# A change to a kernel

A Trainium2 kernel in Tile. Each change is traced through the code before it is run; then its result is given, and at the end why.

## The inputs

From the reference program:

~~~python
D_MODEL = 1024
BATCH = 1
SEQ = 1024
DEPTH = 1
GRID_W = 64
CTX_LEN = 256
HEAD_DIM = 64
W_SC = D_MODEL // 4
W_NA = D_MODEL // 2
NA_HEADS = W_NA // HEAD_DIM
W_CF = D_MODEL // 4
D_MIX = W_SC + W_NA + W_CF
SC_K = 3
CF_K = 31
NA_ROWS = 8
NA_COLS = 16
NORM_EPS = 1e-6
LN_EPS = 1e-5
PROJ_SIZES = [W_SC] * 4 + [W_NA] * 4 + [W_CF] * 3
PROJ_SPLITS = [int(s) for s in np.cumsum(PROJ_SIZES)[:-1]]
D_PROJ = int(sum(PROJ_SIZES))
_first_inputs = first_inputs
_narrow_inputs = first_inputs
A_HEADS = 4
A_HEAD_DIM = 64
A_WIDTH = A_HEADS * A_HEAD_DIM
IDX_HEADS = 4
IDX_DIM = 64
TOPK_MAX = 256
B_GROUPS = 4
B_WIDTH = 256
B_GROUP_DIM = B_WIDTH // B_GROUPS
CHUNK = 128
C_HEADS = 4
C_HEAD_DIM = 32
C_V_DIM = 2 * C_HEAD_DIM
C_WIDTH = C_HEADS * C_V_DIM
N_BRANCH = 3
D_FF = 4 * D_MODEL
Q_BLOCK = 128
EPS = 1e-6
NEG = -1e30
N_IN = sum(IN_SIZES)
_first_inputs_2 = second_inputs
_narrow_inputs_2 = second_inputs
BRANCH_WIDTH = 512
ATTN_HEADS = 8
ATTN_KV_HEADS = 2
WINDOW = 128
def setup_inputs(seed=0):
    out = dict(first_inputs(seed))
    for name, value in second_inputs(seed + 1).items():
        if name != "x":
            out[name + "_2"] = value
    for name, value in third_inputs(seed + 2).items():
        if name != "x":
            out[name + "_3"] = value
    return out
def setup_inputs(seed=0):
    import zlib
    import numpy as np
    out = dict(_drawn_inputs(seed))
    spreads = {}
    factors = {'ctx': 8.0, 'c_ctx': 8.0, 'diff_lambda_2': 26.744, 'attn_sinks_3': 6.074, 'ssd_D_3': 7.962}
    for name, (base, spread) in spreads.items():
        noise = np.random.default_rng([zlib.crc32(name.encode()), seed]).standard_normal(out[name].shape)
        drawn = base * np.exp(spread * noise) if base else spread * noise
        out[name] = __import__('jax').numpy.asarray(drawn.astype(out[name].dtype))
    for name, factor in factors.items():
        out[name] = (out[name] * factor).astype(out[name].dtype)
    return out
~~~

## The kernel

This version passes the check below. Parts that the changes do not touch are left out, as marked.

~~~python
# ... lines 1 to 3 stand in the diff
import concourse.tile as tile
from concourse import mybir
F32 = mybir.dt.float32
F32R = mybir.dt.float32r
I32 = mybir.dt.int32
BF16 = mybir.dt.bfloat16
F16 = mybir.dt.float16
AF = mybir.ActivationFunctionType
OP = mybir.AluOpType
PSUM = bass.MemoryType.PSUM
X = mybir.AxisListType.X
T = 1024
D = 1024
H = 512
NEG = -1e30
NT = 37
LATER_CONV = 3000
LATER_TOPK = 6000
# ... lines 22 to 29 stand in the diff
    def __init__(self):
        self.parts, self.at, self.n = [], {}, 0
    def add(self, name, a):
        assert a.shape[0] == 128 and a.ndim == 2, (name, a.shape)
        self.at[name] = (self.n, a.shape[1])
        self.parts.append(a)
        self.n += a.shape[1]
    def vec(self, name, v):
        self.add(name, v.reshape(-1, 128).T)
    def array(self):
        return np.ascontiguousarray(np.concatenate(self.parts, axis=1))
def blocks(w, kt, cols):
    kk, nn = w.shape
    g = kk // (128 * kt)
    b = nn // cols
    a = w.reshape(g, kt, 128, b, cols).transpose(3, 0, 2, 1, 4)
    return np.ascontiguousarray(a.reshape(b * g, 128, kt * cols))
def mblocks(w, mt):
    kk, nn = w.shape
    kt = kk // 128
    b = nn // (128 * mt)
    a = w.reshape(kt, 128, b, mt, 128).transpose(2, 1, 3, 0, 4)
    return np.ascontiguousarray(a.reshape(b, 128, mt * kt * 128))
def const_pack():
    p = Pack()
    i = np.arange(128)
    f = np.float32
    p.add("ident", np.eye(128, dtype=f))
    p.add("ones2", (i[:, None] // 64 == np.arange(2)[None]).astype(f))
    p.add("ones", np.ones((128, 1), f))
    rel = i[:, None] + 128 - np.arange(256)[None]
# ... lines 61 to 91 left out
def lay_out(inp):
# ... lines 93 to 122 left out
    p.add("kn", rep(g["attn_k_norm_3"][0]))
# ... lines 124 to 169 left out
class Kernel:
    def __init__(self, ctx, tc, A, prm, row, cst):
# ... lines 172 to 178 left out
        self.ps = pool("ps", 3, space=PSUM)
        self.pt = pool("pt", 2, space=PSUM)
        self.po = pool("po", 1, space=PSUM)
        self.sp = None
        self.filler = None
# ... lines 184 to 190 left out
    def smalls(self):
        with self.tc.tile_pool(name=self.name("small"), bufs=1) as self.sp:
            yield
    @contextmanager
    def later(self, n):
        self.tc.cur_priority += n
        yield
# ... lines 198 to 201 left out
    def t(self, dt=F32, shape=(128, 1024), name="t"):
        return self.tp.tile(list(shape), dt, tag="t", name=self.name(name))
    def half(self, dt=F32, n=H, name="h"):
        return self.hp.tile([128, n], dt, tag="h", name=self.name(name))
    def small(self, n, dt=F32, name="s", tag=None, bufs=None):
        kw = {} if bufs is None else {"bufs": bufs}
# ... lines 208 to 227 left out
    def p(self, name, i=None, n=1):
        o, w = self.prm_at[name]
        return self.prm[:, o:o + w] if i is None else self.prm[:, o + i:o + i + n]
# ... lines 231 to 244 left out
    def in_order(self, ins):
        if self.last_load is not None:
# ... lines 247 to 253 left out
    def prefetch(self, *srcs):
        for src in srcs:
            if str(src) not in [key for key, _ in self.loaded]:
                self.loaded.append((str(src), self.load(src)))
# ... lines 258 to 269 left out
    def mm3_steps(self, ps, lh, ll, rh, rl, n):
        mm = self.nc.tensor.matmul
        for k in range(n):
            mm(ps, lh(k), rh(k), start=(k == 0), stop=False)
            mm(ps, ll(k), rh(k), start=False, stop=False)
            mm(ps, lh(k), rl(k), start=False, stop=(k == n - 1))
            yield
    def mm3(self, *args):
        for _ in self.mm3_steps(*args):
            pass
    def dense_steps(self, srcs, act, kt, epi, lead=0, halves=(0, 1), beside=None):
        mt = 8 // kt
        m0 = 0
        for i0 in ([0] if lead else []) + list(range(lead, len(srcs))):
            grp = range(0, lead) if (lead and i0 == 0) else [i0]
            ws = [self.weights(srcs[i]) for i in grp]
            self.prefetch(*srcs[grp[-1] + 1:grp[-1] + 1 + AHEAD])
            for i in grp:
                if beside is not None:
                    beside(i)
            for hf in halves:
                for j, (wh, wl) in enumerate(ws):
                    for m in range(mt):
                        ps = self.bank(self.acc)
                        sl = lambda w: (lambda k: w[:, (m * kt + k) * 128:(m * kt + k + 1) * 128])
                        yield from self.mm3_steps(ps, sl(wh), sl(wl), lambda k: act[k][hf][:, :H],
                                                  lambda k: act[k][hf][:, H:], kt)
                        epi(m0 + j * mt + m, hf, ps)
            m0 += mt * len(ws)
    def dense(self, *args, **kw):
        for _ in self.dense_steps(*args, **kw):
            pass
    def fill(self, n=1):
        for _ in range(n):
# ... lines 304 to 309 stand in the diff
            w = lambda i: (lambda k: ws[k // 4][i][:, (k % 4) * 256:(k % 4 + 1) * 256])
            for tt in range(ntok // 2):
                ps = self.bank(self.acc)
                for j in range(2):
                    tk = tt * 2 + j
                    self.mm3(ps[:, j * 256:(j + 1) * 256], lambda k: lhs(k, tk)[0], lambda k: lhs(k, tk)[1], w(0), w(1), 8)
                epi(g, tt, ps)
    def toks(self, act):
        def f(k, tk):
            a = act[k][tk // 4]
            o = (tk % 4) * 128
            return a[:, o:o + 128], a[:, H + o:H + o + 128]
        return f
    def acts(self, n, halves=(0, 1)):
        return [{hf: self.t(F32R, name="act") for hf in halves} for _ in range(n)]
    def split_into(self, slot, src, o=0, he="act", le="pool"):
        n = src.shape[1]
        self.split(src, slot[:, o:o + n], slot[:, H + o:H + o + n], he, le)
    def rsqrt(self, out, v, n):
        nc = self.nc
        y = self.small(n, name="rsy", tag=f"rsy{n}", bufs=2)
        a = self.small(n, name="rsa", tag=f"rsa{n}", bufs=2)
        nc.vector.tensor_scalar(y.bitcast(I32), v.bitcast(I32), 1, None, op0=OP.logical_shift_right)
        nc.vector.tensor_scalar(y.bitcast(I32), y.bitcast(I32), -1.0, 1597463007.0, op0=OP.mult, op1=OP.add)
        for i in range(3):
            nc.vector.tensor_tensor(a, y, v, OP.mult)
            nc.vector.scalar_tensor_tensor(a, a, -0.5, y, op0=OP.mult, op1=OP.mult)
            nc.vector.scalar_tensor_tensor(out if i == 2 else y, a, 1.5, y, op0=OP.add, op1=OP.mult)
    def colsum(self, cols, rhs=None):
        rhs = self.c("ones") if rhs is None else rhs
        w = rhs.shape[1]
        ps = self.bank(self.ps)
# ... lines 342 to 345 left out
    def rstd(self, cols, scale, eps, rhs=None):
        ps = self.colsum(cols, rhs)
        n = ps.shape[1]
        v = self.small(n, name="var", tag=f"var{n}", bufs=2)
        self.nc.vector.tensor_scalar(v, ps, scale, eps, op0=OP.mult, op1=OP.add)
# ... lines 351 to 354 left out
        ps = self.bank(pool or self.ps)
# ... lines 356 to 361 left out
    def silu2(self, out, src, tmp):
        nc = self.nc
        nc.scalar.activation(tmp, src, AF.Tanh, scale=0.5)
        nc.vector.scalar_tensor_tensor(out, tmp, 1.0, src, op0=OP.add, op1=OP.mult)
def pipeline(n, stages):
    for t in range(n + len(stages) - 1):
        for s, f in enumerate(stages):
            if f is not None and 0 <= t - s < n:
                f(t - s)
class SumSq:
    def __init__(self, k):
        self.k, self.a, self.slot = k, {}, None
    def add(self, key, src, scale=None):
        k = self.k
        sq = k.half(name="sq")
        if scale is None:
            k.nc.scalar.activation(sq, src, AF.Square)
        else:
            k.nc.scalar.activation(sq, src, AF.Square, scale=scale)
        if key in self.a:
            k.nc.vector.tensor_tensor(self.a[key], self.a[key], sq, OP.add)
        else:
            if self.slot is None:
# ... lines 385 to 387 left out
def hs(hf):
    return slice(hf * H, (hf + 1) * H)
def taps(s):
    return slice(max(0, -s), T - max(0, s)), slice(max(0, s), T + min(0, s))
def block1(k, x_out):
# ... lines 393 to 409 left out
    k.silu2(sc, cc, tt)
# ... lines 411 to 422 left out
    def mod_columns(part, rows):
        ps = k.bank(k.pt)
        for j in range(2):
            r = k.half(name="mrow")[:4]
# ... lines 427 to 446 left out
        r, _ = k.rstd(k.tiles4(ss.a[hf]), 1.0 / D, 1e-6)
# ... lines 448 to 464 left out
    W = A["w1"]
# ... lines 466 to 469 left out
    for f in range(2):
# ... lines 471 to 473 left out
        def epi(m, hf, ps, p=p, u=u, zg=zg):
            if m == 0:
                nc.scalar.activation(p[:, hs(hf)], ps, AF.Copy, scale=0.5)
            elif m == 1:
                t = k.half()
                nc.scalar.activation(t, ps, AF.Tanh, scale=0.5)
                nc.vector.scalar_tensor_tensor(u[:, hs(hf)], t, 1.0, p[:, hs(hf)],
                                               op0=OP.add, op1=OP.mult)
            else:
                t = k.half()
                k.silu2(zg[:, hs(hf)], ps, t)
        k.dense([W[20 + f], W[22 + f], W[24 + f]], act, 8, epi, lead=3 if f == 0 else 0)
        sg_cf.append(zg)
        up.append(u)
# ... lines 488 to 493 left out
    r, _ = k.rstd([[sq[i // 4][:, (i % 4) * 256 + tt * 128:(i % 4) * 256 + tt * 128 + 128] for i in range(8)]
                   for tt in range(2)], 1.0 / D, 1e-6)
    R = k.bcast(r)[:, :256]
    cact = []
    for i in range(2):
        hh, hl = k.t(F32R, name="ch"), k.t(F32R, name="cl")
        for j in range(4):
            m = i * 4 + j
            s = slice(j * 256, (j + 1) * 256)
            u = k.half(name="cu")[:, :256]
# ... lines 504 to 507 left out
            cact.append((hh[:, s], hl[:, s]))
    conv = []
    w0 = k.prm_at["conv_cf"][0]
    with k.later(LATER_CONV):
        for f in range(2):
# ... lines 513 to 519 left out
            conv.append(a)
    for f in range(2):
        zh = k.t(name="zh")
        u = k.t(name="su")
        sg = k.t(name="sg")
        def epi(m, hf, ps, f=f, zh=zh, u=u, sg=sg):
            if m == 0:
                nc.scalar.copy(zh[:, hs(hf)], ps)
            elif m == 1:
                nc.vector.tensor_tensor(u[:, hs(hf)], zh[:, hs(hf)], ps, OP.mult)
            elif m == 2:
                k.silu2(sg[:, hs(hf)], ps, k.half())
            else:
                nc.vector.scalar_tensor_tensor(sg[:, hs(hf)], sg[:, hs(hf)], 0.5, ps, op0=OP.mult, op1=OP.mult)
        k.dense([W[0 + f], W[4 + f], W[6 + f], W[2 + f]], act, 8, epi)
# ... lines 535 to 540 left out
        nc.vector.tensor_tensor(y[f], cv, sg, OP.mult)
    for hf in range(2):
# ... lines 543 to 552 left out
        r, _ = k.rstd([[sq[f][:, j * 128:(j + 1) * 128] for f in range(2)] for j in range(4)], 1.0 / 256, 1e-5)
        R = k.bcast(r)
        for f in range(2):
            nc.vector.scalar_tensor_tensor(conv[f][:, s], conv[f][:, s], k.p("ln_cf_g", f), R, op0=OP.mult, op1=OP.mult)
            nc.gpsimd.tensor_scalar(conv[f][:, s], conv[f][:, s], k.p("ln_cf_b", f), 0.0, op0=OP.add, op1=OP.add)
            k.silu2(conv[f][:, s], conv[f][:, s], up[f][:, s])
# ... lines 559 to 563 left out
    k.dense_tok([A["w1v"][i] for i in range(4)],
                lambda i, tk: [a[:, tk * 128:(tk + 1) * 128] for a in cact[i]], epi_vc, ntok=2)
    kk = [k.t(F32R, name="k") for _ in range(8)]
    kc2 = [k.half(F32R, name="kc") for _ in range(4)]
# ... lines 568 to 572 left out
    for m in range(4):
        wh, wl = k.weights(W[12 + m])
        sl = lambda w: (lambda i: w[:, i * 128:(i + 1) * 128])
        for hf in range(2):
# ... lines 577 to 580 left out
        ps = k.bank(k.acc)
# ... lines 582 to 585 left out
    def epi_v(g, tt, ps):
        st = k.half(name="vst")
        nc.scalar.copy(st, ps)
        nc.sync.dma_start(vd[2 * tt:2 * tt + 2, :, g * 256:(g + 1) * 256].rearrange("a p n -> p a n"),
                          st.rearrange("p (a n) -> p a n", a=2))
# ... lines 591 to 593 left out
    def epi_q(m, hf, ps):
        for c in range(2):
            o = qr[2 * hf + c].rearrange("p (cb m r c) -> p cb m r c", cb=2, m=4, r=8)[:, :, m]
            nc.scalar.activation(o, ps.rearrange("p (r cb c) -> p cb r c", r=8, cb=4)[:, 2 * c:2 * c + 2, ::-1, ::-1], AF.Copy, scale=0.125)
    rows2 = [k.bank(k.ps) for _ in range(2)]
    k.dense([W[8 + m] for m in range(4)], act, 8, epi_q, beside=lambda i: mod_rows(2, i, rows2))
    def g_dense(*ms, **kw):
        def epi_g(m, hf, ps):
            k.silu2(y[2 + ms[m]][:, hs(hf)], ps, k.half())
        k.dense([W[16 + m] for m in ms], act, 8, epi_g, **kw)
# ... lines 604 to 616 left out
    masks, qs, st = {}, {}, {}
    def na_load(i):
# ... lines 619 to 642 left out
        st[i] = dict(h=h, rh=rh, cb=cb, tile_i=tile_i, b=b, nr=nr, r0=NA_R0[rh], c0=NA_C0[cb], C=NA_C[cb], n=n)
    def na_scores(i):
        z = st[i]
        h, nr, r0, c0, C, n = (z[v] for v in ("h", "nr", "r0", "c0", "C", "n"))
        z["bm"] = k.half(n=512, name="bm")
# ... lines 648 to 655 left out
    def na_softmax(i):
        z = st[i]
# ... lines 658 to 670 left out
    def na_values(i):
        z = st.pop(i)
# ... lines 673 to 676 left out
        for s in range(3):
            w = min(4, nr - 4 * s) * C
            nc.tensor.transpose(pa[:w, s * 128:(s + 1) * 128], P[:, s * 4 * C:s * 4 * C + w], k.c("ident"))
            chunks.append((w, s, vr[cb, r0 // 4 + s][:w, h * 64:(h + 1) * 64]))
        for s in range(2):
            nc.tensor.transpose(pb[:, s * 128:(s + 1) * 128], P[:, n + s * 128:n + (s + 1) * 128], k.c("ident"))
            chunks.append((128, 4 + s, vc[:, s * 512 + h * 64:s * 512 + (h + 1) * 64]))
# ... lines 684 to 692 left out
        if hh == 0:
            na_o[0] = k.bank(k.po)[:, :128]
# ... lines 695 to 702 left out
    pipeline(64, [na_load, None, na_scores, na_softmax, na_values])
# ... lines 704 to 708 left out
    def load_x(m):
        x.append(k.t(name="x1"))
        k.in_order(nc.sync.dma_start(x[m], A["xT"][m]))
    def epi_o(hf):
        def f(m, _, ps):
            nc.vector.scalar_tensor_tensor(x[m][:, hs(hf)], ps, mod[:, 16 + m, 0:1], x[m][:, hs(hf)],
                                           op0=OP.mult, op1=OP.add)
            x_out(m, hf, x[m])
        return f
    for hf in range(2):
        k.dense([A["w1o"][m] for m in range(8)], ya, 8, epi_o(hf), halves=(hf,),
# ... lines 720 to 725 left out
class Renorm:
    def __init__(self, k, g1, g2=None, early=0):
# ... lines 728 to 731 left out
        if g2 is not None:
# ... lines 733 to 736 left out
    def add(self, m, hf, x):
        self.s1.add(hf, x[:, hs(hf)])
        if self.g2 is not None:
            self.s2.add(hf, x[:, hs(hf)], scale=self.g1[:, m:m + 1])
    def finish(self, hf, x):
        k, nc = self.k, self.k.nc
        if self.g2 is None:
# ... lines 744 to 755 left out
        if hf:
            for _ in range(self.n_early):
                self.early.append(k.t(name="early"))
# ... lines 759 to 765 left out
        if self.g2 is not None:
# ... lines 767 to 771 left out
    def __call__(self, m, hf, x):
        if m is None:
# ... lines 774 to 776 left out
def merge(k, act, gates, branch, y, kt, merged):
# ... lines 778 to 780 left out
    for m in range(8):
# ... lines 782 to 784 left out
        if first:
            merged.append(k.t(name="mg"))
        sl = lambda w, o=0: (lambda i: w[:, (o + i) * 128:(o + i + 1) * 128])
        for hf in range(2):
# ... lines 789 to 793 left out
            tg = k.half(name="tg")
            nc.scalar.activation(tg, ps, AF.Tanh, scale=0.5)
            if first:
                nc.vector.scalar_tensor_tensor(merged[m][:, hs(hf)], tg, 1.0, pu, op0=OP.add, op1=OP.mult)
            else:
                nc.vector.scalar_tensor_tensor(tg, tg, 1.0, pu, op0=OP.add, op1=OP.mult)
                nc.gpsimd.tensor_tensor(merged[m][:, hs(hf)], merged[m][:, hs(hf)], tg, OP.add)
def transposed(k, P, n, evac, put):
    nc = k.nc
    out = []
    for b0 in range(0, n // 128, 4):
        nb = min(4, n // 128 - b0)
        pt = k.bank(k.pt)
        for j in range(nb):
            nc.tensor.transpose(pt[:, j * 128:(j + 1) * 128], P[:, (b0 + j) * 128:(b0 + j + 1) * 128], k.c("ident"))
        PT = k.half(name="PT")
        if evac(b0 // 4) == "act":
            nc.scalar.copy(PT[:, :nb * 128], pt[:, :nb * 128])
        else:
            nc.vector.tensor_copy(PT[:, :nb * 128], pt[:, :nb * 128])
        out.append((b0, nb, PT))
    for b0, nb, PT in out:
        for j in range(nb):
            put(b0 + j, PT[:, j * 128:(j + 1) * 128])
def block2(k, act, xs, x_out):
    nc, A = k.nc, k.A
    W = A["w2"]
    dn = [k.dp.tile([2, 256, T], F32, name=n) for n in ("dq", "dk")]
    def epi_c(m, hf, ps):
        f, side = divmod(m, 2)
        h, l = k.half(F32R, name="ch"), k.half(F32R, name="cl")
        nc.scalar.copy(h, ps)
# ... lines 826 to 832 stand in the diff
    k.dense_tok([A["w2v"][2 + i] for i in range(2)], k.toks(act), epi_cv)
    val = lambda v, tk, h: v[tk // 4][:, (tk % 4) * 256 + h * 64:(tk % 4) * 256 + (h + 1) * 64]
    k.load_rows()
    causalr = k.small(128, F32R, name="causalr")
    nc.vector.tensor_copy(causalr, k.r("causal"))
    lt = k.small(4, name="lam")
    junk = k.small(32, name="junk")
    lq = k.r("lam")
    for j in range(2):
        nc.vector.tensor_tensor_reduce(junk, lq[:, 64 * j:64 * j + 32], lq[:, 64 * j + 32:64 * j + 64], 1.0, 0.0,
                                       op0=OP.mult, op1=OP.add, accum_out=lt[:, j:j + 1])
    nc.scalar.activation(lt[:, 0:2], lt[:, 0:2], AF.Exp)
    nc.vector.scalar_tensor_tensor(lt[:, 2:3], lt[:, 1:2], 0.2, lt[:, 0:1], op0=OP.subtract, op1=OP.subtract)
    yc = [k.t(name="yc") for _ in range(2)]
    stack, st = {}, {}
    SC = 32 ** -0.5
    def d_load(n):
        h, i = divmod(n, 8)
        if i == 0:
            for cm in range(2):
                for side in range(2):
                    a = stack[h, cm, side] = k.t(F32R, name="stack")
                    src = dn[side]
                    row = (2 * h + cm) * 32
                    dup, part = [0, 2], [256 * T, 2]
                    o = [[T, 32], [1, T]]
                    for j in range(2):
                        nc.sync.dma_start(a[j * 64:(j + 1) * 64].bitcast(F32),
                                          bass.AP(tensor=src.tensor, offset=src.offset + row * T + (j * 256 * T if side else 0),
                                                  ap=[dup if side else part] + o))
    def d_scores(n):
        h, i = divmod(n, 8)
        w = (i + 1) * 128
        z = st[n] = dict(S=[])
        for cm in range(2):
            q, kk = stack[h, cm, 0], stack[h, cm, 1]
            k.fill(D_FILL)
            for c in range((w + H - 1) // H):
# ... lines 871 to 876 left out
                z["S"].append((cm, c, m, ps))
    def d_softmax(n):
        h, i = divmod(n, 8)
        w = (i + 1) * 128
        z = st[n]
        nch = len(z["S"]) // 2
        s = k.small(16, name="dst", tag="dst", bufs=4)
        E = z["E"] = [k.t(name="e") for _ in range(2)]
        for cm in range(2):
# ... lines 886 to 893 left out
            for c in range(nch):
                _, _, m, ps = z["S"][cm * nch + c]
                nc.scalar.activation(E[cm][:, c * H:c * H + m], ps[:, :m], AF.Exp, bias=s[:, 12 + cm:13 + cm], scale=SC,
# ... lines 897 to 903 left out
    def d_values(n):
# ... lines 905 to 907 left out
        o = k.bank(k.po)[r, :128]
        def put(c, pt):
            nc.tensor.matmul(o, val(cv, c, h), pt, start=(c == 0), stop=(c == i))
        transposed(k, st.pop(n)["E"][0], (i + 1) * 128, lambda b: "act", put)
        nc.scalar.copy(yc[pr][r, i * 128:(i + 1) * 128], o)
    iq, ikw = [], []
    def i_steps(m):
        if m == 2:
            ikw.append(k.t(name="ikw"))
        else:
            iq.extend(k.t(F32R, name="iq") for _ in range(2))
        def epi(_, hf, ps):
            if m == 2:
                nc.scalar.copy(ikw[0][:, hs(hf)], ps)
                return
            for hh in range(2):
                r, o = slice(hh * 64, hh * 64 + 64), slice(64 - hh * 64, 128 - hh * 64)
                a = iq[2 * m + hh][:, hs(hf)]
                nc.scalar.copy(a[r], ps[r])
                nc.vector.tensor_tensor(a[o], ps[r], a[r].bitcast(F32), OP.subtract)
        yield from k.dense_steps([W[m]], act, 8, epi)
    ikhl, ikts = [], []
    iw = k.small(32, name="iw")
    def i_keys():
        ikt = k.half(name="ikt")
        ikts.append(ikt)
        mv = k.small(16, name="mv")
        st = k.small(48, name="st")
        for b in range(2):
            pt = k.bank(k.pt)
            for j in range(4):
                t0 = (b * 4 + j) * 128
                nc.tensor.transpose(pt[:, j * 128:(j + 1) * 128], ikw[0][:, t0:t0 + 128], k.c("ident"))
            v = pt.rearrange("p (j n) -> p j n", j=4)
            nc.vector.tensor_copy(ikt[:, b * 256:(b + 1) * 256].rearrange("p (j n) -> p j n", j=4), v[:, :, :64])
            nc.vector.tensor_scalar(iw[:, b * 16:(b + 1) * 16].rearrange("p (j n) -> p j n", j=4), v[:, :, 64:68], 0.5, None,
                                    op0=OP.mult)
        for j in range(8):
            nc.vector.bn_stats(st[:, 6 * j:6 * j + 6], ikt[:, 64 * j:64 * j + 64])
            nc.vector.bn_aggr(mv[:, 2 * j:2 * j + 2], st[:, 6 * j:6 * j + 6])
        var = k.small(8, name="ivar")
        nc.vector.tensor_scalar(var, mv.rearrange("p (j v) -> p j v", v=2)[:, :, 1], 1e-6, None, op0=OP.add)
        rs = k.small(8, name="irs")
        k.rsqrt(rs, var, 8)
        for j in range(8):
            nc.vector.tensor_scalar(ikt[:, 64 * j:64 * j + 64], ikt[:, 64 * j:64 * j + 64], mv[:, 2 * j:2 * j + 1], rs[:, j:j + 1],
                                    op0=OP.subtract, op1=OP.mult)
        i3 = ikt.rearrange("p (j n) -> p j n", j=8)
        nc.vector.tensor_tensor(i3, i3, k.r("ikg").unsqueeze(1).to_broadcast([128, 8, 64]), OP.mult)
        nc.vector.tensor_tensor(i3, i3, k.r("ikb").unsqueeze(1).to_broadcast([128, 8, 64]), OP.add)
    def i_split():
        ikt = ikts[0]
        ikh, ikl = (k.t(F32R, name=n) for n in ("ikh", "ikl"))
        ikhl.extend((ikh, ikl))
        for b in range(2):
            pt = k.bank(k.pt)
            for j in range(4):
                nc.tensor.transpose(pt[:64, j * 128:(j + 1) * 128], ikt[:, (b * 4 + j) * 64:(b * 4 + j + 1) * 64], k.c("ident"))
            for r in (slice(0, 64), slice(64, 128)):
# ... lines 967 to 972 stand in the diff
                i_keys()
            elif m == 0:
                i_split()
# ... lines 976 to 985 stand in the diff
    head_norm(k, yc, g08, 1.0 / 64, lambda pr, hf, u: k.split_into(ycs[pr][hf], u))
    uu, vv = ([k.t(name=n) for _ in range(2)] for n in ("uu", "vv"))
    def epi_uv(m, hf, ps):
        a = k.half(name="ge")
        nc.scalar.activation(a, ps, AF.Square)
        nc.vector.tensor_scalar(a, a, 0.044715, 1.0, op0=OP.mult, op1=OP.add)
        nc.vector.tensor_tensor(a, a, ps, OP.mult)
        nc.scalar.activation(a, a, AF.Tanh, scale=0.7978845608028654)
        nc.vector.scalar_tensor_tensor((uu, vv)[m // 2][m % 2][:, hs(hf)], a, 1.0, ps, op0=OP.add, op1=OP.mult)
    k.dense([W[11 + i] for i in range(4)], act, 8, epi_uv)
    ws = k.half(name="ws")
    w3 = ws.rearrange("p (g t) -> p g t", g=4)
    nc.gpsimd.tensor_tensor(w3, k.r("sguw").rearrange("p (g t) -> p g t", g=4),
                            k.c("tri").unsqueeze(1).to_broadcast([128, 4, 128]), OP.mult)
    vn = [k.t(name="vn") for _ in range(2)]
    mv = k.small(16, name="smv", tag="s16")
    st = k.small(48, name="sst", tag="s48")
    for tt in range(4):
        pt = k.bank(k.pt)
        for j in range(2):
            for f in range(2):
                t0 = (tt * 2 + j) * 128
                nc.tensor.transpose(pt[:, j * 256 + f * 128:j * 256 + (f + 1) * 128], vv[f][:, t0:t0 + 128], k.c("ident"))
        nc.scalar.activation(vn[tt // 2][:, hs(tt % 2)], pt, AF.Copy, scale=0.5)
    for j in range(8):
        nc.vector.bn_stats(st[:, 6 * j:6 * j + 6], vn[j // 4][:, (j % 4) * 256:(j % 4 + 1) * 256])
        nc.vector.bn_aggr(mv[:, 2 * j:2 * j + 2], st[:, 6 * j:6 * j + 6])
    var = k.small(8, name="svar", tag="s8")
    nc.vector.tensor_scalar(var, mv.rearrange("p (j v) -> p j v", v=2)[:, :, 1], 1e-6, None, op0=OP.add)
    rs = k.small(8, name="srs", tag="s8")
    k.rsqrt(rs, var, 8)
# ... lines 1017 to 1024 left out
    for i in range(2, 8):
        w = (i + 1) * 128
        s = score[i] = score[2][:, 384:1024] if i == 4 else k.half(name="score") if i == 3 else k.t(name="score")
        for c0 in range(0, w, H):
            n = min(H, w - c0)
            for h in range(4):
# ... lines 1031 to 1033 left out
                rl = k.half(name="rl")
                nc.scalar.activation(rl[:, :n], ps[:, :n], AF.Relu, scale=0.125)
# ... lines 1036 to 1040 left out
        nc.gpsimd.affine_select(s[:, w - 128:w], s[:, w - 128:w], pattern=[[-1, 128]], compare_op=OP.is_ge, fill=-3e38,
                                base=0, channel_multiplier=1)
    ks = [k.t(BF16, (128, 2048), name="keep"), score[7].bitcast(BF16)]
    jk, kh, eq_ = (k.half(BF16, 1024, name=n) for n in ("jk", "kh", "eq"))
    cum_ = k.half(F16, 1024, name="cum")
# ... lines 1046 to 1089 left out
    for hf in range(2):
        for pr in range(2):
# ... lines 1092 to 1097 left out
            u = k.half(name="sg")
# ... lines 1099 to 1103 left out
    merge(k, act, [W[31 + i] for i in range(8)], [A["w2b"][4 + i] for i in range(2)], ycs, 2, merged)
    merge(k, act, [W[23 + i] for i in range(8)], [A["w2b"][2 + i] for i in range(2)], ybs, 2, merged)
# ... lines 1106 to 1110 left out
    aqk, st = {}, {}
    a_item = lambda n: (n // 8, (0, 1, 7, 6, 5, 4, 3, 2)[n % 8])
    def a_load(n):
# ... lines 1114 to 1117 left out
        def epi_a(m, hf, ps):
            nc.scalar.activation(qk[m][:, hs(hf)], ps, AF.Copy, scale=(0.125, 1.0)[m])
        k.dense([W[3 + pr], W[5 + pr]], act, 8, epi_a)
    def a_scores(n):
# ... lines 1122 to 1124 left out
        z = st[n] = dict(S=[])
        for c in range((w + H - 1) // H):
            m = min(H, w - c * H)
            for hh in range(2):
# ... lines 1129 to 1131 left out
                z["S"].append((c, hh, m, ps))
    def a_softmax(n):
        pr, i = a_item(n)
        w = (i + 1) * 128
        z = st[n]
# ... lines 1137 to 1139 left out
        for c, hh, m, ps in z["S"]:
# ... lines 1141 to 1153 left out
    def a_values(n):
        pr, i = a_item(n)
        P = st.pop(n)["P"]
        o = k.bank(k.po)[:, :128]
# ... lines 1158 to 1164 left out
    pipeline(16, [a_load, a_scores, a_softmax, a_values])
    merge(k, act, [W[15 + i] for i in range(8)], [A["w2b"][i] for i in range(2)], yas, 2, merged)
# ... lines 1167 to 1170 left out
    for c in range(8):
        fa = k.acts(4)
        def epi1(m, hf, ps, fa=fa):
            r = k.half(name="relu")
# ... lines 1175 to 1177 left out
        k.dense([A["wf1"][4 * c + i] for i in range(4)], h2, 8, epi1, lead=3 if c == 0 else 0)
        src = [A["wf2"][4 * c + i] for i in range(4)]
        if c < 7:
            def epi2(m, hf, ps):
                nc.vector.tensor_tensor(x[m][:, hs(hf)], x[m][:, hs(hf)], ps, OP.add)
            k.dense(src, fa, 4, epi2)
        else:
            for hf in range(2):
# ... lines 1186 to 1188 left out
                k.dense(src, fa, 4, epi3, halves=(hf,))
                x_out(None, hf, x)
    return x
def head_norm(k, ys, g, scale, put, eps=1e-6):
# ... lines 1193 to 1195 left out
    for i, hf in parts:
        sq = k.half(name="hsq")
        nc.scalar.activation(sq, ys[i][:, hs(hf)], AF.Square)
        cols += k.tiles4(sq)
    r, _ = k.rstd(cols, scale, eps, rhs=k.c("ones2"))
    for j, (i, hf) in enumerate(parts):
        rb = k.half(name="rb")
# ... lines 1203 to 1213 left out
def out_phase(k, merged, w, x, x_out):
    nc = k.nc
    ms = k.acts(8)
    for hf in range(2):
        for m in range(8):
            k.split_into(ms[m][hf], merged[m][:, hs(hf)], le="pool" if m % 2 else "dve")
    for hf in range(2):
        def epi(m, _, ps, hf=hf):
            nc.vector.scalar_tensor_tensor(x[m][:, hs(hf)], ps, 0.5, x[m][:, hs(hf)], op0=OP.mult, op1=OP.add)
            x_out(m, hf, x[m])
        k.dense([w[m] for m in range(8)], ms, 8, epi, halves=(hf,))
        x_out(None, hf, x)
def block3(k, act, xs, early, out):
    nc, A = k.nc, k.A
    W = A["w3"]
# ... lines 1229 to 1232 left out
    def decays():
# ... lines 1234 to 1240 left out
        nc.scalar.activation(e[R8], e[R8], AF.Exp, scale=-1.0)
# ... lines 1242 to 1285 left out
    k.dense([W[0]] + [W[1 + f] for f in order], act, 8, epi_x, lead=3)
    R, tm = dec["R"], dec["tm"]
    sz = [k.t(name="sz") for _ in range(4)]
    def epi_z(m, hf, ps):
        k.silu2(sz[m][:, hs(hf)], ps, sz[m][:, hs(hf)])
    for a in sz:
        nc.gpsimd.memset(a[:, 0:1], 0.0)
    with k.later(LATER_SZ):
        k.dense([W[9 + i] for i in range(4)], act, 8, epi_z)
    v3 = lambda a, n: a.rearrange("p (h n) -> p h n", n=n)
    st = {}
    def s_load(n):
        c, g = divmod(n, 2)
        tk = slice(c * 128, (c + 1) * 128)
        col = lambda o: tm[:, c * 96 + o + 4 * g:c * 96 + o + 4 * g + 4]
        pt = k.bank(k.pt)
        for j in range(2):
            nc.tensor.transpose(pt[:, j * 128:(j + 1) * 128], xb[2 * g + j][:, tk], k.c("ident"))
        nc.tensor.transpose(pt[:, 256:384], xb[4 + g][:, tk], k.c("ident"))
        xt, ee = k.t(name="xt"), k.t(name="ee")
        pa, pc = k.bank(k.ps), k.bank(k.ps)
        st[n] = dict(xd=xt[:, 0:256], xw=xt[:, 256:512], bt=xt[:, 512:640], S=xt[:, 640:896], last=xt[:, 896:900],
                     mt=ee[:, :H], cp=ee[:, H:], pa=pa, pc=pc)
        z = st[n]
# ... lines 1310 to 1312 left out
        for h in range(4):
            nc.tensor.matmul(pa[:, h * 128:(h + 1) * 128], k.c("ident")[:8, 4 * g + h:4 * g + h + 1].to_broadcast([8, 128]),
                             R[0:8, tk], start=True, stop=True)
        nc.tensor.matmul(pc[:, :128], xb[4 + g][:, tk], xb[6 + g][:, tk], start=True, stop=True)
# ... lines 1317 to 1320 left out
    def s_weigh(n):
        c, g = divmod(n, 2)
        z = st[n]
        tk = slice(c * 128, (c + 1) * 128)
        nc.vector.tensor_tensor(v3(z["mt"], 128), v3(z["mt"], 128), z["pc"][:, :128].unsqueeze(1).to_broadcast([128, 4, 128]), OP.mult)
        if c:
            nc.scalar.copy(z["last"], v3(z["cp"], 128)[:, :, 127])
            nc.gpsimd.tensor_tensor(v3(z["cp"], 128), v3(z["cp"], 128), xb[6 + g][:, tk].unsqueeze(1).to_broadcast([128, 4, 128]), OP.mult)
    def s_out(n):
        c, g = divmod(n, 2)
        z = st[n]
        S = st[n - 2]["S"] if c else None
        tk = slice(c * 128, (c + 1) * 128)
        po = k.bank(k.po)
        for h in range(4):
            o = po[(h % 2) * 64:(h % 2 + 1) * 64, (h // 2) * 128:(h // 2 + 1) * 128]
# ... lines 1337 to 1347 left out
        for j in range(2):
            f = 2 * g + j
            nc.vector.scalar_tensor_tensor(xb[f][:, tk], xb[f][:, tk], k.p("ssd_D", f), po[:, j * 128:(j + 1) * 128],
                                           op0=OP.mult, op1=OP.add)
    pipeline(16, [s_load, s_weigh, s_out])
    yc = [xb[f] for f in range(4)]
    for hf in range(2):
# ... lines 1355 to 1357 left out
    for hf in range(2):
        for g in range(2):
            sq = [k.half(name="gsq") for _ in range(2)]
# ... lines 1361 to 1363 left out
    r, _ = k.rstd(cols, 1.0 / 256, 1e-6)
    for hf in range(2):
# ... lines 1366 to 1374 left out
    G = [{}, {}]
    c3 = lambda a: a.rearrange("p (c t) -> p c t", t=64)
    hd = lambda hh: slice(hh * 64, (hh + 1) * 64)
    def g_qk(pr):
        z = G[pr]
        z["q"], z["k"] = k.t(name="gq"), k.t(name="gk")
        def epi_g(m, hf, ps):
            nc.scalar.activation(z["qk"[m]][:, hs(hf)], ps, AF.Copy, scale=(0.125, 1.0)[m])
        k.dense([W[23 + pr], W[25 + pr]], act, 8, epi_g)
# ... lines 1384 to 1389 left out
    def g_decays(pr):
# ... lines 1391 to 1393 left out
        for hf in range(2):
            ps = k.bank(k.ps)
            nc.tensor.matmul(ps, wup[:, pr * 128:(pr + 1) * 128], gd[:16, hs(hf)], start=True, stop=True)
            e = k.half(name="lse")
            nc.scalar.activation(e, ps, AF.Abs, bias=b)
            nc.scalar.activation(e, e, AF.Exp, scale=-1.0)
# ... lines 1400 to 1407 left out
        nc.scalar.activation(rst, bc, AF.Exp, scale=1.0 / 16)
        nc.scalar.activation(bc, bc, AF.Exp, scale=-1.0 / 16)
        nc.scalar.activation(ls, ls, AF.Exp, scale=1.0 / 16)
# ... lines 1411 to 1431 left out
    def g_scores(pr, tt):
# ... lines 1433 to 1435 left out
        tk = slice(tt * 128, (tt + 1) * 128)
        at = z["at"][tt % 2]
        pa = k.bank(k.ps)
        for hh in range(2):
            nc.tensor.matmul(pa[:, hh * 128:(hh + 1) * 128], z["ki"][:, tk], z["qz"][hh][:, tk], start=True, stop=True)
# ... lines 1441 to 1443 left out
        for cc in range(2):
# ... lines 1445 to 1452 left out
            if S is None:
# ... lines 1454 to 1456 left out
            z["S"].append(S2)
    def g_out(pr, tt):
        z = G[pr]
        tk = slice(tt * 128, (tt + 1) * 128)
        po = k.bank(k.po)
        for hh in range(2):
            oh = po[:, hh * 128:(hh + 1) * 128]
            inter = [cc for cc in range(2) if z["S"][2 * tt + cc] is not None]
# ... lines 1465 to 1468 left out
        for hh in range(2):
            (nc.scalar.copy if hh else nc.vector.tensor_copy)(z["o"][hh][:, tk], po[:, hh * 128:(hh + 1) * 128])
    def g_norm(pr):
        z = G[pr]
        cols = []
        for hh in range(2):
            for hf in range(2):
                sq = k.half(name="osq")
                nc.scalar.activation(sq, z["o"][hh][:, hs(hf)], AF.Square)
                cols += k.tiles4(sq)
        r, _ = k.rstd(cols, 1.0 / 128, 1e-6)
# ... lines 1480 to 1486 left out
    def gg_dense(i):
        gg.append(k.t(name="gg"))
        def epi(m, hf, ps):
            k.silu2(gg[i][:, hs(hf)], ps, gg[i][:, hs(hf)])
        k.dense([W[27 + i]], act, 8, epi)
# ... lines 1492 to 1498 left out
    for pr in range(2):
        if pr:
            g_prep(1)
        for t in range(9):
            if t < 8:
                g_scores(pr, t)
            if t in (2, 5):
                gg_dense(2 * pr + t // 3)
            if t:
                g_out(pr, t - 1)
        g_norm(pr)
    yb = G[0]["o"] + G[1]["o"]
    ang = k.t(name="ang")
    co, si = k.t(name="cos"), k.t(name="sin")
    ni = k.t(I32, name="posi")
    pos = A["pos"]
    k.in_order(nc.sync.dma_start(ni, bass.AP(tensor=pos.tensor, offset=pos.offset, ap=[[0, 128], [1, T]])))
    nc.vector.tensor_copy(ang, ni)
    nc.vector.tensor_scalar(ang, ang, k.c("invf"), None, op0=OP.mult)
    nf = ni.bitcast(F32)
    for out_, quarter in ((si, 0.0), (co, 0.25)):
        nc.vector.tensor_scalar(nf, ang, 1.0 / (2 * np.pi), quarter, op0=OP.mult, op1=OP.add)
        nc.vector.tensor_scalar(nf, nf, 12582912.0, -12582912.0, op0=OP.add, op1=OP.add)
        nc.vector.scalar_tensor_tensor(out_, nf, -6.28125, ang, op0=OP.mult, op1=OP.add)
        nc.vector.scalar_tensor_tensor(out_, nf, -TWO_PI_2, out_, op0=OP.mult, op1=OP.add)
        nc.vector.scalar_tensor_tensor(out_, nf, -TWO_PI_3, out_, op0=OP.mult, op1=OP.add)
        if quarter:
            nc.vector.tensor_scalar(out_, out_, float(np.float32(np.pi / 2)), None, op0=OP.add)
        nc.vector.tensor_scalar(out_, out_, PI_BELOW, -PI_BELOW, op0=OP.min, op1=OP.max)
        nc.scalar.activation(out_, out_, AF.Sin)
    g8 = k.small(1, name="g8")
# ... lines 1530 to 1541 stand in the diff
        nc.vector.scalar_tensor_tensor(raw, raw, g, B, op0=OP.mult, op1=OP.mult)
        s = hs(hf)
        for b in range(4):
            i, o = (slice(32 * j, 32 * j + 32) for j in (b, b ^ 1))
# ... lines 1546 to 1558 stand in the diff
    vt = k.t(name="vt")
    for b2 in range(2):
        pt = k.bank(k.pt)
# ... lines 1562 to 1580 stand in the diff
        z = st[i] = dict(S=[])
        for hh in range(2):
            ps = k.sbank()
            kx = (kn if hh == g else ks)[hd(hh), k0:k0 + w]
            for j in range(2):
                nc.tensor.matmul(ps[:, j * 256:j * 256 + w], q[2 * g + j][hd(hh), n * 128:(n + 1) * 128], kx, start=True, stop=True)
            z["S"].append(ps)
    def w_softmax(i):
        g, n = divmod(i, 8)
        w = 128 if n == 0 else 256
        z = st[i]
        band = k.c("band")[:, 256 - w:]
        sink = sinks[:, 4 * g:4 * g + 4]
        mx = k.small(16, name="wmx", bufs=4)
        sm = k.small(8, name="wsm", bufs=4)
        z["P"] = [k.half(name="P") for _ in range(2)]
        part = lambda h: z["P"][h % 2][:, (h // 2) * 256:(h // 2) * 256 + w]
        for h in range(4):
            nc.vector.tensor_tensor_reduce(part(h), z["S"][h % 2][:, (h // 2) * 256:(h // 2) * 256 + w], band, 1.0, sink[:, h:h + 1],
                                           op0=OP.add, op1=OP.max, accum_out=mx[:, h:h + 1])
        nc.vector.tensor_scalar(mx[:, 4:8], mx[:, 0:4], -1.0, None, op0=OP.mult)
        nc.vector.tensor_tensor(mx[:, 8:12], sink, mx[:, 4:8], OP.add)
        for h in range(4):
            nc.scalar.activation(part(h), part(h), AF.Exp, bias=mx[:, 4 + h:5 + h], accum_out=sm[:, h:h + 1])
        nc.scalar.activation(mx[:, 8:12], mx[:, 8:12], AF.Exp)
        nc.vector.tensor_tensor(sm[:, 4:8], sm[:, 0:4], mx[:, 8:12], OP.add)
        nc.vector.reciprocal(sm[:, 0:4], sm[:, 4:8])
        for h in range(4):
            nc.vector.tensor_scalar(part(h), part(h), sm[:, h:h + 1], None, op0=OP.mult)
    def w_values(i):
        g, n = divmod(i, 8)
        nb = 1 if n == 0 else 2
        w = nb * 128
        P = st.pop(i)["P"]
        po = k.bank(k.po)
        for j in range(2):
            pt = k.bank(k.pt)
            for hh in range(2):
                for b2 in range(nb):
                    nc.tensor.transpose(pt[:, (hh * nb + b2) * 128:(hh * nb + b2 + 1) * 128],
# ... lines 1621 to 1626 stand in the diff
                    nc.tensor.matmul(po[hd(hh), j * 128:(j + 1) * 128], vt[:, tb * 128 + g * 64:tb * 128 + (g + 1) * 64],
# ... lines 1628 to 1644 stand in the diff
                k.in_order(nc.sync.dma_start(y[f], ycd[f]))
        ys = k.acts(4)
        for hf in range(2):
            for m in range(4):
                k.split_into(ys[m][hf], y[m][:, hs(hf)])
        merge(k, act, gate(b), wb(b), ys, 4, merged)
    x = project_out(k, merged, A["w3o"], xs, None)
    def done(m, hf, xm):
        if m is not None:
            nc.sync.dma_start(out[m][:, hs(hf)], xm[:, hs(hf)])
    out_phase(k, merged, A["w3o"], x, done)
TWO_PI_2 = float(np.float32(np.round((2 * np.pi - 6.28125) * 2.0 ** 21) / 2.0 ** 21))
TWO_PI_3 = float(np.float32(2 * np.pi - 6.28125 - TWO_PI_2))
PI_BELOW = 3.1415925
def program(tc, A, prm, row, cst, out):
    with ExitStack() as ctx:
        k = Kernel(ctx, tc, A, prm, row, cst)
        k.load_consts()
        r1 = Renorm(k, k.p("final_g"), k.p("attn_norm_g"))
        with k.smalls():
            block1(k, r1)
        r2 = Renorm(k, k.p("final2"), k.p("norm3"), early=3)
        with k.smalls():
            block2(k, r1.act, r1.xs, r2)
        with k.smalls():
            block3(k, r2.act, r2.xs, r2.early, out)
def kernel(**inputs):
    import concourse.bacc as bacc
    from concourse.bass_utils import run_bass_kernel_spmd
    arrays, prm, row, cst = lay_out(inputs)
    nc = bacc.Bacc("TRN2", target_bir_lowering=False, num_devices=1)
# ... lines 1676 to 1682 left out
~~~

## The check

Each version is built for the chip and then run in the instruction-level simulator with its race detector on. The run must end, and the outputs must be finite and agree with the reference within bounds. A version can fail by a data race, a semaphore race, a deadlock, NaN or inf, wrong values, a read of memory that it has not written, or a refusal by the build. The simulator fills memory that was never written with NaN and refuses most reads of bytes that still belong to an earlier tile. Tile gives a tile its slot at its first write; tiles of one tag take their slots in the order in which the code first writes them, while other ready work may be reordered; a deadlock over slots is found when the kernel is built. The race detector takes semaphore waits and drains, with what follows from them, as order. Queue order serves between TensorE's matmuls and transposes, except in the row-tile case below; on another engine it does not order a compute instruction's write after an earlier compute instruction's read, whatever the distance. It also counts as data races, when nothing orders them, two engines on one PSUM bank and 32-partition quadrant, reads included; two matmuls from different row tiles of one tiling mode into one bank and quadrant; and two Pool instructions in which different Q7 cores both read or both write the same 16 partitions, the cores being counted from each operand's start partition. A wait on an engine's compute instruction covers its earlier compute instructions. Most reads of SBUF or PSUM bytes last written under another tensor's name are refused, padding included.

## Change 1, to the kernel above

~~~diff
--- before.py
+++ after.py
@@ -1,3 +1,4 @@
+import itertools
 from contextlib import ExitStack, contextmanager
 import numpy as np
 import concourse.bass as bass
@@ -22,8 +23,12 @@
 LATER_SPILL = 300
 LATER_SZ = 400
 AHEAD = 1
+W_FILL = (2, 1, 1)
 G_AT = ()
-D_START = 4
+D_START = 0
+D_START2 = -1
+D_LAG = 0
+D_EARLY = 3
 D_FILL = 1
 ADA_LE = ["dve", "pool"] * 4
 class Pack:
@@ -304,6 +309,9 @@
             if self.filler is None or next(self.filler, self) is self:
                 self.filler = None
                 return
+    def drain(self):
+        while self.filler is not None:
+            self.fill()
     def dense_tok(self, srcs, lhs, epi, ntok=8):
         for g in range(len(srcs) // 2):
             ws = [self.weights(srcs[2 * g + i]) for i in range(2)]
@@ -826,7 +834,7 @@
         nc.vector.tensor_tensor(l, ps, h.bitcast(F32), OP.subtract)
         for part, a in enumerate((h, l)):
             nc.sync.dma_start(dn[side][part, f * 128:(f + 1) * 128, hs(hf)], a.bitcast(F32))
-    k.dense([W[7], W[9], W[8], W[10]], act, 8, epi_c, lead=3)
+    k.dense([W[7], W[9]], act, 8, epi_c, lead=2)
     cv = [k.t(name="cv") for _ in range(2)]
     def epi_cv(g, tt, ps):
         nc.scalar.copy(cv[tt // 2][:, (tt % 2) * H:(tt % 2 + 1) * H], ps)
@@ -967,6 +975,8 @@
                 nc.scalar.copy(ikh[r, hs(b)], pt[:64])
                 nc.vector.tensor_tensor(ikl[r, hs(b)], pt[:64], ikh[:64, hs(b)].bitcast(F32), OP.subtract)
     def fillers():
+        yield from k.dense_steps([W[8], W[10]], act, 8, lambda m, hf, ps: epi_c(m + 2, hf, ps))
+    def fillers2():
         for m in (2, 0, 1):
             yield from i_steps(m)
             if m == 2:
@@ -976,10 +986,14 @@
     def d_start(n):
         if n == D_START:
             k.filler = fillers()
-    pipeline(32, [d_load, None, None, d_start, d_scores, d_softmax, d_values])
-    for _ in k.filler or ():
-        pass
-    k.filler = None
+        elif n == 13:
+            k.drain()
+        elif n == D_START2:
+            k.filler = fillers2()
+    pipeline(32, [d_start] + [None] * D_LAG + [d_load] + [None] * D_EARLY + [d_scores, d_softmax, d_values])
+    if D_START2 < 0:
+        k.filler = fillers2()
+    k.drain()
     g08 = k.small(1, name="g08")
     nc.vector.tensor_scalar(g08, k.p("subln"), 0.8, None, op0=OP.mult)
     ycs = k.acts(2)
@@ -1530,12 +1544,14 @@
     nc.vector.tensor_scalar(g8, k.p("qn"), 0.125, None, op0=OP.mult)
     sinks = k.small(8, name="sinks")
     k.in_order(nc.sync.dma_start(sinks, A["sinks"]))
-    def rope(dst, hf, ps, g):
+    def rope_steps(dst, hf, ps, g):
         raw, sq = k.half(name="raw"), k.half(name="qsq")
         nc.scalar.copy(raw, ps)
         nc.scalar.activation(sq, ps, AF.Square)
+        yield
         r, _ = k.rstd(k.tiles4(sq), 1.0 / 64, 1e-6, rhs=k.c("ones2"))
         nc.vector.tensor_copy(sq.rearrange("p (a b) -> p a b", b=64), r.unsqueeze(2).to_broadcast([128, 8, 64]))
+        yield
         B = k.bank(k.ps)
         for j in range(4):
             nc.tensor.matmul(B[:, j * 128:(j + 1) * 128], sq[:, j * 128:(j + 1) * 128], k.c("ident"), start=True, stop=True)
@@ -1546,13 +1562,19 @@
             (nc.vector if b < 2 else nc.gpsimd).tensor_tensor(dst[o, s], raw[i], si[i, s], OP.mult)
         nc.gpsimd.tensor_tensor(sq, raw, co[:, s], OP.mult)
         nc.vector.tensor_tensor(dst[:, s], dst[:, s], sq, OP.add)
+    ropes = []
+    def turn(new=None):
+        ropes[:] = [r for r in ropes if next(r, r) is not r]
+        if new is not None:
+            next(new)
+            ropes.append(new)
     kn, vf = k.t(name="kn"), k.t(name="vf")
     def epi_kv(m, hf, ps):
-        if m == 0:
-            rope(kn, hf, ps, k.p("kn"))
-        else:
+        turn(rope_steps(kn, hf, ps, k.p("kn")) if m == 0 else None)
+        if m:
             nc.scalar.copy(vf[:, hs(hf)], ps)
     k.dense([W[17], W[18]], act, 8, epi_kv)
+    turn()
     ks = k.t(name="ks")
     nc.scalar.copy(ks[:64], kn[64:])
     nc.vector.tensor_copy(ks[64:], kn[:64])
@@ -1562,19 +1584,34 @@
         for j in range(4):
             nc.tensor.transpose(pt[:, j * 128:(j + 1) * 128], vf[:, (b2 * 4 + j) * 128:(b2 * 4 + j + 1) * 128], k.c("ident"))
         nc.scalar.copy(vt[:, hs(b2)], pt)
-    q, sg, st = [], [], {}
-    def q_dense(i):
+    q, st = [], {}
+    def q_steps(i):
         q.append(k.t(name="q"))
-        k.dense([W[13 + i]], act, 8, lambda m, hf, ps: rope(q[i], hf, ps, g8))
-    def sg_dense(i):
-        sg.append(k.t(name="sg"))
-        k.dense([W[19 + i]], act, 8, lambda m, hf, ps: k.silu2(sg[i][:, hs(hf)], ps, sg[i][:, hs(hf)]))
-    fill = {3: (q_dense, 2), 5: (q_dense, 3), 8: (sg_dense, 2), 10: (sg_dense, 3)}
+        yield from k.dense_steps([W[13 + i]], act, 8, lambda m, hf, ps: turn(rope_steps(q[i], hf, ps, g8)))
+    yw = []
+    def sg_steps(i):
+        def epi(m, hf, ps):
+            turn()
+            t = k.half(name="sg")
+            k.silu2(t, ps, t)
+            y = yw[i][:, hs(hf)]
+            nc.gpsimd.tensor_tensor(y, y, t, OP.mult)
+        yield from k.dense_steps([W[19 + i]], act, 8, epi)
+    def fillers():
+        yield from q_steps(2)
+        yield from q_steps(3)
+        for _ in range(2):
+            turn()
+            yield
+        for i in range(4):
+            yield from sg_steps(i)
     def w_scores(i):
-        if i in fill:
-            f, j = fill[i]
-            f(j)
         g, n = divmod(i, 8)
+        k.fill(W_FILL[0])
+        if n == 0:
+            if g:
+                k.fill(34 - 8 * sum(W_FILL))
+            yw.extend(k.t(name="yw") for _ in range(2))
         nb = 1 if n == 0 else 2
         w = nb * 128
         k0 = (n - nb + 1) * 128
@@ -1621,6 +1658,7 @@
                                         P[hh][:, j * 256 + b2 * 128:j * 256 + (b2 + 1) * 128], k.c("ident"))
             PT = k.half(name="PT")
             nc.scalar.copy(PT[:, :2 * w], pt[:, :2 * w])
+            k.fill(W_FILL[1 + j])
             for hh in range(2):
                 for b2 in range(nb):
                     tb = n - nb + 1 + b2
@@ -1628,17 +1666,18 @@
                                      PT[:, (hh * nb + b2) * 128:(hh * nb + b2 + 1) * 128], start=(b2 == 0), stop=(b2 == nb - 1))
         tk = slice(n * 128, (n + 1) * 128)
         for j in range(2):
-            y = sg[2 * g + j][:, tk]
-            nc.vector.scalar_tensor_tensor(y, po[:, j * 128:(j + 1) * 128], 0.5, y, op0=OP.mult, op1=OP.mult)
-    q_dense(0)
-    q_dense(1)
-    sg_dense(0)
-    sg_dense(1)
+            nc.scalar.activation(yw[2 * g + j][:, tk], po[:, j * 128:(j + 1) * 128], AF.Copy, scale=0.5)
+    k.filler = itertools.chain(q_steps(0), q_steps(1))
+    k.drain()
+    turn()
+    turn()
+    k.filler = fillers()
     pipeline(16, [w_scores, w_softmax, w_values])
+    k.drain()
     merged = []
     gate = lambda b: [W[31 + 8 * b + i] for i in range(8)]
     wb = lambda b: [A["w3b"][4 * b + i] for i in range(4)]
-    for b, y in ((1, yb), (0, sg), (2, None)):
+    for b, y in ((1, yb), (0, yw), (2, None)):
         if y is None:
             y = [k.t(name="yc") for _ in range(4)]
             for f in range(4):
~~~

### Trace

1. Hunks in order.
 - Import of itertools, and constants: W_FILL=(2,1,1), D_START=0, D_START2=-1, D_LAG=0, D_EARLY=3.
 - New `drain`: runs the filler generator until it is None.
 - block2: the dense over W[7], W[9], W[8], W[10] loses W[8] and W[10] (rows 128 to 255 of the DRAM tiles `dn`). They become `fillers`, and the old fillers become `fillers2`.
 - The d pipeline gets new stages, and `fillers2` runs after it.
 - block3: `rope` becomes a three-part generator advanced by `turn`. It holds the `h`-tag tiles raw and sq across parts, and uses `ps` banks in parts 2 and 3.
 - `q`, `sg`: now generators fed by `k.fill`. `yw` replaces `sg` as the output, with the gate multiplied in afterwards on Pool.
 - The merge takes `yw`.

2. block2, index mapping. `mt = 8 // kt` is 1, so the dense over W[7], W[9] calls epi_c with m=0,1, giving (f,side)=(0,0),(0,1). The filler calls `epi_c(m + 2, ...)`, giving (1,0) for W[8] and (1,1) for W[10]. The old list held the same pairs at positions 2 and 3. The mapping is kept.

3. block2: is the f=1 half of `dn` stored before its loads are emitted? `row = (2 * h + cm) * 32` is 0,32 for h=0, 64,96 for h=1, and 128 upwards from h=2, so the first load of late rows is d_load(16). The stages are d_start (0), d_load (1), three None, d_scores (5), d_softmax (6), d_values (7). d_start(0) at t=0 sets the filler. d_scores(0) comes at t=5 with two fills each, so 16 of the filler's 32 yields are used by t=12. d_start(13) at t=13 calls `k.drain()`, which also runs the last epi_c. d_load(16) is at t=17. The store precedes the load in code, and `elif n == 13:` closes this.

4. block2, later users. `elif n == D_START2` never holds with -1. `if D_START2 < 0: k.filler = fillers2()` then `k.drain()` runs the index projections before `ycs`. `drain` ends because `fill` sets `self.filler = None` when next returns the sentinel. So iq, ikh and ikl are all written before the score loop reads them. The slot counts of the `h` and acc pools stand in lines left out, so no sum can be formed.

5. block3, rope parts. Part 1 (raw, sq) runs at `next(new)`. Part 2 (rstd, broadcast into sq) runs at the next turn. Part 3 (bank B and the writes to `dst[o, s]` and `dst[:, s]`) runs at the turn after. So dst is untouched until the second turn after the start.
 For kn: epi hf0 starts rope K0; epi hf1 puts K0 in part 2 and starts K1; m=1 hf0 finishes K0 and gives K1 part 2; m=1 hf1 finishes K1. The trailing `turn()` finds nothing. `ks` then reads a complete kn.

6. block3, q[0] and q[1]. The chain is drained. At its end q[1] hf1 has just started, and q[1] hf0 has had part 2. The two `turn()` calls finish both. w_scores(0) to w_scores(7) read q[0] and q[1], which are complete.

7. block3, q[2] and q[3]. How many `next` calls must precede their use? One q_steps yields after each k: 8 per half, 16 in all, and epi for a half runs on the call after its eighth yield.
 - Call 9: q[2] hf0 (A0) starts.
 - Call 17: A0 part 2, A1 starts.
 - Call 25: A0 part 3, A1 part 2, and q[3] hf0 (B0) does part 1.
 - Call 32: only the last k step of q[3] hf1.
 - Call 33: epi hf1 gives A1 part 3, B0 part 2 and B1 part 1. q_steps(3) ends, and the loop's first `turn()` gives B0 part 3 and B1 part 2, then yields.
 - Call 34: second `turn()`, B1 part 3.
 So q[3] columns 0 to 511 are first written in call 33 and the rest in call 34. That is where the constant 34 comes from.

8. How many calls have run when w_scores(8) emits its matmuls? `pipeline` runs `for s, f in enumerate(stages)` ascending, with scores(t), softmax(t-1), values(t-2).
 - t=0: scores(0), 2 calls. t=1: 2 more, total 4.
 - t=2: scores(2) 2 and values(0) 1+1, total 8.
 - Each of t=3 to t=7 adds 4: totals 12, 16, 20, 24, 28. At t=7 the values item is values(5).
 - t=8: scores(8) runs first. `k.fill(W_FILL[0])` brings 30; then n == 0 and g == 1, so `k.fill(34 - 8 * sum(W_FILL))` is fill(2), bringing 32.
 values(6), which would give two more, comes after scores(8) in the same t. The expression assumes 32 earlier calls, but only 30 exist.

9. Could another fill make up the two? w_softmax has none, and w_scores and w_values are fully printed with three sites. The filler is set fresh just before the pipeline by `k.filler = fillers()`, after the earlier drain and turns left `ropes` empty, so no stale calls help. Yield counts: `mm3_steps` yields once for each k in range(8), and there is no lead. The count stands at 32.

10. What w_scores(8) then does: i=8 gives g=1, n=0, and `q[2 * g + j][hd(hh), n * 128:(n + 1) * 128]` reads q[2] and q[3] at columns 0 to 127. q[2] hf0 was written in call 25. q[3] was made by `q.append(k.t(name="q"))` in call 17, but no instruction has written it: B0 has run only part 1, into raw and sq. The matmul for j=1 is therefore traced ahead of every write of q[3]. Tile's dependencies come from access history, so the later rope write is ordered after this read, not before it. The tile has no slot or data of its own at that read.

11. yw, briefly. w_values writes all 128 columns per n. sg_steps(0) starts at call 35 and its epi hf0 is at call 43, hf1 at 51. values(7) ends at call 38, so yw[0] is written before it is read. yw[2] and yw[3] are read only from call 75, while the pipeline makes 66 calls, so these fall in the final drain. The Pool multiply has both inputs in SBUF, since silu2 leaves its result in `t`, so the ban on GpSimd touching PSUM in the Trainium skill's PSUM page is respected.

12. Weighing. block2 closes on order. In block3 the head group change falls two filler steps short, and w_scores(8) reads q[3] before anything writes it. That holds on every schedule, since it is fixed by trace order. The forecast is a refused read of unwritten memory. A complaint from the build or a slot deadlock over the same read is the next likeliest form, and NaN in the output the one after.

Verdict before the run: it reads memory that it has not written, or goes out of bounds (chance of passing: 6 in 100).

### Result

The version read memory that it had not written, or went out of bounds.

~~~text
RuntimeError: Attempt to read data for sbuf tensor q_3659_21930 (id: 2311) accessed memory that's potentially conflicting with
  - gq_3367_20069 (line 208, 
~~~

## Trying a fix

Step 8 found the shortfall and step 10 the read: 32 calls, not 34, precede w_scores(8). The refused q_3659_21930 is most likely q[3]; its read overlaps bytes of gq_3367_20069, to which the cut line 208 belongs. The top-up must supply 4 calls.

~~~diff
--- before.py
+++ after.py
@@ -1611,5 +1611,5 @@
         if n == 0:
             if g:
-                k.fill(34 - 8 * sum(W_FILL))
+                k.fill(34 - 9 * W_FILL[0] - 6 * sum(W_FILL[1:]))
             yw.extend(k.t(name="yw") for _ in range(2))
         nb = 1 if n == 0 else 2
~~~

The top-up becomes 34 - 18 - 12 = 4, so call 34 and both halves of q[3] precede the read. Later, yw[0] is first multiplied at call 43, after values(7) ends at call 40; yw[2] waits for call 75 against 68 pipeline calls. No tile is added. The risk is a bank or slot deadlock around the ropes of calls 33 and 34, or a fault that the refusal hid. Chance of passing: 85 in 100.

The patched version passed the check.

The run confirms that four top-up calls close the refused read; the patched version was not run on a chip. It cures the fault by running filler steps 33 and 34, which `values(6)` ran before, ahead of the matmuls of `w_scores(8)`; `values(6)` still makes its own two calls, which now run steps 35 and 36. One word in the text before the run is too strong: "must supply 4 calls". Item 8 reads columns 0 to 127, which call 33 writes, so three would do for it. The fourth completes q[3].

## Why change 1 failed

The rule comes from the check: most reads of bytes of an earlier tile under a new name are refused, this matmul's among them. Trace order sets the dependency, so a filler step emitted after a read cannot feed it.

In the kernel before the change, the `fill` table ran `q_dense(2)` and `q_dense(3)` whole at items 3 and 5, ahead of item 8. A chip would be harmed (not run): the matmul precedes every write of q[3] in the code, so the scores would use stale bytes.

The trace in hindsight. The forecast was right. Steps 7 and 8 decided it, and their counts hold.

Step 4 left slot sums open because lines are left out, and nothing later leaned on them. The result settles step 12's doubt between a refused read, a build complaint and NaN: the build finished, and the simulator refused the read. The patched version clears steps 3 and 4 for the check. It also clears step 11's order, with 68 pipeline calls in place of 66.

To carry over. When generator steps are spread over pipeline stages and a constant catches up before a first use, count the calls actually emitted before that use, leaving out later stages of recent items, and compare with the call that writes the last of the columns which that use reads.
